# A change to a kernel

A Trainium2 kernel in Tile. Each change is traced through the code before it is run; then its result is given, and at the end why.

## The inputs

From the reference program:

~~~python
D_MODEL = 1024
BATCH = 1
SEQ = 256
DEPTH = 2
N_A_LAYERS = DEPTH // 2
N_B_LAYERS = DEPTH - N_A_LAYERS
HEAD_DIM = 64
SB_HEADS = D_MODEL // HEAD_DIM
NSA_HEADS = D_MODEL // HEAD_DIM
NSA_KV_GROUPS = 4
NSA_HPG = NSA_HEADS // NSA_KV_GROUPS
CMP_LEN = 32
CMP_STRIDE = 16
CMP_HIDDEN = 256
SEL_LEN = 64
SEL_TOPK = 16
WINDOW = 512
D_FF = 4 * D_MODEL
ROPE_THETA = 500000.0
ROT_DIM = HEAD_DIM // 4
Q_BLOCK = 128
NORM_EPS = 1e-5
NEG = -1e30
FORCED_SCORE = 1e6
kernel_name = "yoco_stickbreaking_nsa_hybrid"
_drawn_inputs = setup_inputs
def setup_inputs(seed: int = 0) -> dict:
    key = jax.random.key(seed)
    ks = jax.random.split(key, 16)
    f32 = jnp.float32
    def w(k, shape, fan_in):
        return jax.random.normal(k, shape, f32) * fan_in ** -0.5
    x = jax.random.normal(ks[0], (BATCH, SEQ, D_MODEL), f32)
    norm_gain = 1.0 + 0.02 * jax.random.normal(ks[1], (DEPTH, 2, D_MODEL), f32)
    sb_w_qkv = w(ks[2], (N_A_LAYERS, D_MODEL, 3 * SB_HEADS * HEAD_DIM), D_MODEL)
    sb_w_o = w(ks[3], (N_A_LAYERS, SB_HEADS * HEAD_DIM, D_MODEL), SB_HEADS * HEAD_DIM)
    kv_norm = 1.0 + 0.02 * jax.random.normal(ks[4], (D_MODEL,), f32)
    nsa_w_kv = w(ks[5], (D_MODEL, 3 * 2 * NSA_KV_GROUPS * HEAD_DIM), D_MODEL)
    cmp_pos = 0.1 * jax.random.normal(ks[6], (2, CMP_LEN, HEAD_DIM), f32)
    cmp_w1 = w(ks[7], (2, CMP_LEN * HEAD_DIM, CMP_HIDDEN), CMP_LEN * HEAD_DIM)
    cmp_w2 = w(ks[8], (2, CMP_HIDDEN, HEAD_DIM), CMP_HIDDEN)
    nsa_w_q = w(ks[9], (N_B_LAYERS, D_MODEL, NSA_HEADS * HEAD_DIM + 3 * NSA_HEADS), D_MODEL)
    nsa_gate_b = 0.1 * jax.random.normal(ks[10], (N_B_LAYERS, 3 * NSA_HEADS), f32)
    nsa_w_o = w(ks[11], (N_B_LAYERS, NSA_HEADS * HEAD_DIM, D_MODEL), NSA_HEADS * HEAD_DIM)
    mlp_w1 = w(ks[12], (DEPTH, D_MODEL, D_FF), D_MODEL)
    mlp_w2 = w(ks[13], (DEPTH, D_FF, D_MODEL), D_FF)
    final_norm = 1.0 + 0.02 * jax.random.normal(ks[14], (D_MODEL,), f32)
    return {"x": x, "norm_gain": norm_gain, "sb_w_qkv": sb_w_qkv, "sb_w_o": sb_w_o,
            "kv_norm": kv_norm, "nsa_w_kv": nsa_w_kv, "cmp_pos": cmp_pos, "cmp_w1": cmp_w1,
            "cmp_w2": cmp_w2, "nsa_w_q": nsa_w_q, "nsa_gate_b": nsa_gate_b, "nsa_w_o": nsa_w_o,
            "mlp_w1": mlp_w1, "mlp_w2": mlp_w2, "final_norm": final_norm}
def setup_inputs(seed=0):
    import zlib
    import numpy as np
    out = dict(_drawn_inputs(seed))
    spreads = {}
    factors = {'kv_norm': 8.0, 'cmp_pos': 3.185, 'nsa_gate_b': 6.347, 'final_norm': 2.868}
    for name, (base, spread) in spreads.items():
        noise = np.random.default_rng([zlib.crc32(name.encode()), seed]).standard_normal(out[name].shape)
        drawn = base * np.exp(spread * noise) if base else spread * noise
        out[name] = __import__('jax').numpy.asarray(drawn.astype(out[name].dtype))
    for name, factor in factors.items():
        out[name] = (out[name] * factor).astype(out[name].dtype)
    return out
~~~

## The kernel

This version passes the check below. Parts that the changes do not touch are left out, as marked.

~~~python
from contextlib import ExitStack
import concourse.bass as bass
import concourse.tile as tile
from concourse import mybir
from concourse._compat import with_exitstack
F32 = mybir.dt.float32
F32R = mybir.dt.float32r
BF16 = mybir.dt.bfloat16
AF = mybir.ActivationFunctionType
OP = mybir.AluOpType
AX = mybir.AxisListType
P = 128
D = 1024
T = 2
NK = D // P
NH = 16
DH = 64
NP = NH // 2
NG = 4
NC = 15
DFF = 4096
NFC = 16
NGN = 6
NV = 4
EPS = 1e-5
NEG = -1e30
GELU_C = 2.0 * 0.7978845608028654
FEWER = tuple(range(2, 14))
C_ID, C_CA, C_CAP, C_ANY, C_COS, C_SIN, C_BLK, C_PW, C_END = (
    0, 128, 256, 640, 642, 674, 706, 710, 711)
SEG = P + 1
ROW = 3 * SEG
INS = (
# ... lines 34 to 38 left out
NSA = (
# ... lines 40 to 54 left out
def hybrid_kernel(ctx, tc, x, xca, xcb, eye, gcols, gfin, wqk, wva, wvb, wo0, wkv, wq, wg, rot, wo1, w1, w2, cw1, cw2, cpos, gate_b, cmask, consts, out):
    nc = tc.nc
    cp = ctx.enter_context(tc.tile_pool(name="cp", bufs=1))
    wp = ctx.enter_context(tc.tile_pool(name="wp", bufs=3))
    sp = ctx.enter_context(tc.tile_pool(name="sp", bufs=2))
    ps = ctx.enter_context(tc.tile_pool(name="ps", bufs=4, space=bass.MemoryType.PSUM))
    nc.scalar.preload_act_table_set("natural_log_exp_and_others")
    def f32(a):
        return a.bitcast(F32)
    def big(shape, dt, name):
        return cp.tile(shape, dt, tag="e", name=name, bufs=3)
    def pair(shape, name):
        return cp.tile([P, 2, *shape], F32R, tag="x", name=name, bufs=2)
    def bank(name, dt=F32):
        return ps.tile([P, 512], dt, tag="a", name=name, bufs=4)
    def bank2(name):
        return ps.tile([P, 512], F32, tag="z", name=name, bufs=4)
    stream = []
    def feed(src, n, plain=False):
        stream.append((src, n, plain))
        return len(stream) - 1
    made, raws = [], {}
    ahead = [0]
    cur, at = [-1], [0, 0]
    mixed = {}
    sums = []
    def fetch():
        while ahead[0] < len(stream) and stream[ahead[0]][2]:
            ahead[0] += 1
        if ahead[0] < len(stream):
            j = ahead[0]
            src, n, _ = stream[j]
            raws[j] = big([P, n], F32, "raw") if j == NV - 1 else wp.tile([P, n], F32, tag="raw", name="raw", bufs=4)
            if j in mixed:
                nc.sync.dma_start(raws[j][:, 0:1536], src[:, 512:2048])
            elif j >= NV:
                nc.sync.dma_start(raws[j], src)
            ahead[0] += 1
    def v_load(j, a, b):
        q = 2 * j + a // D
        src = wva[4 * j + a // 512] if q < 3 else wvb[q - 3]
        nc.sync.dma_start(raws[j][:, a:b], src)
    pinned = [False]
    def dve(ins):
        if pinned[0]:
            tc.keep_in_program_order(ins)
    def cast(dh, dl, src, r):
        nc.scalar.copy(dh[:, r], src[:, r])
        dve(nc.vector.tensor_sub(dl[:, r], src[:, r], f32(dh[:, r])))
    owed = []
    def split(pin=False):
        j, c = at
        src, n, plain = stream[j]
        if plain:
            made.append([wp.tile([P, n], F32, tag=f"w{a}", name="wc", bufs=3) for a in "hl"])
            for a in range(2):
                nc.sync.dma_start(made[j][a], src[a])
            at[:] = (j + 1, 0)
            return
        if c == 0:
            made.append((wp.tile([P, n], F32R, tag="wh", name="wh", bufs=3),
                         wp.tile([P, n], F32R, tag="wl", name="wl", bufs=3)))
        if j in mixed:
            h, lo = made[j]
            raw = raws[j]
            tx, th, tl = mixed[j]
            t = tx.rearrange("p a q -> p (a q)")
            if c == 0:
                cast(h, lo, raw, slice(0, 1536))
                at[:] = (j, 1024)
            else:
                dve(nc.vector.tensor_add(tx[:, 2], tx[:, 1], raw[:, 0:512]))
                dve(nc.vector.tensor_add(tx[:, 3], tx[:, 2], raw[:, 1024:1536]))
                fetch()
                for r in (slice(0, D), slice(D, 2 * D)):
                    owed.append((th, tl, t, r))
                at[:] = (j + 1, 0)
            return
        m = n // 4 if j < 2 else n // 2
        r = slice(c, c + m)
        h, lo = made[j]
        ins = nc.scalar.copy(h[:, r], raws[j][:, r])
        if pin:
            tc.keep_in_program_order(ins)
        dve(nc.vector.tensor_sub(lo[:, r], raws[j][:, r], f32(h[:, r])))
        at[:] = (j, c + m) if c + m < n else (j + 1, 0)
        if c + m == n:
            fetch()
    def pay(k=1):
        for _ in range(min(k, len(owed))):
            cast(*owed.pop(0))
            if len(owed) % 2 == 0 and sums:
                for part in sums.pop(0)():
                    part()
    def W(i, n=None, keep=None):
        while at[0] < i or at[0] == i and n is not None and at[1] < n or at[0] == i and n is None:
            split()
        cur[0] = max(cur[0], i if keep is None else keep)
        return made[i]
    def step(k=1, end=None, pin=False):
        for _ in range(k):
            if at[0] < min(cur[0] + 3, end or len(stream)):
                split(pin)
    i_v = [feed(None, 2 * D) for j in range(NV)]
    i_qk = [feed(wqk[p], 2048) for p in range(NP)]
    i_o0 = [[feed(wo0[n, i], 2048) for n in range(2)] for i in range(2)]
    def feed_mlp(layer):
        wa, wb = [], []
        for c in range(NFC):
            wa.append(feed(w1[layer, c], 2048))
            if 0 < c < NFC - 1:
                wb.append(feed(w2[layer, c - 1], 2048))
        return wa, wb + [feed(w2[layer, c], 2048) for c in (NFC - 2, NFC - 1)]
    i_m = [feed_mlp(0)]
    i_kv, i_c, i_q, i_o1 = [{} for _ in range(3)], [{}, {}], {}, [{}, {}]
    for f, *a in NSA:
        if f == "kv":
            i_kv[a[0]][a[1]] = feed(wkv[a[0], a[1]], 2048)
        elif f == "cw" and a[1] == 0:
            i_c[a[0]] = feed(cw1[a[0]], 2048, True)
        elif f == "q" and a[1] == 0:
            i_q[a[0]] = feed(wq[a[0]], 2048)
        elif f == "o" and a[1] not in i_o1[a[0]]:
            i_o1[a[0]][a[1]] = feed(wo1[a[1], a[0]], 2048)
    i_m.append(feed_mlp(1))
    strict = [False]
    def pe(ins):
        if strict[0]:
            tc.keep_in_program_order(ins)
    def mm3(o, a, b, first, last):
        pe(nc.tensor.matmul(o, a[0], b[0], start=first, stop=False, skip_group_check=True))
        pe(nc.tensor.matmul(o, a[0], b[1], start=False, stop=False, skip_group_check=True))
        pe(nc.tensor.matmul(o, a[1], b[0], start=False, stop=last, skip_group_check=True))
    def mm(o, a, b, first, last):
        pe(nc.tensor.matmul(o, a, b, start=first, stop=last, skip_group_check=True))
    def tr(o, a):
        pe(nc.tensor.transpose(o, a, ident))
    def wide(o, a, xt, k, part, first, last):
        if part == 0:
            mm(o, a[0], xt[2][:, k, :, :], first, False)
        else:
            mm(o[:, 0:T * P], a[1], xt[0][:, k, :], False, last)
    def tok(xt, k, t):
        return xt[0][:, k, t * P:(t + 1) * P], xt[1][:, k, t * P:(t + 1) * P]
    def both(xt, k):
        return xt[0][:, k, :], xt[1][:, k, :]
    def cut(hl, a, b):
        return hl[0][:, a:b], hl[1][:, a:b]
    zero = cp.tile([P, 512], BF16, name="zero")
    nc.vector.memset(zero, 0.0)
    ident = cp.tile([P, P], F32, name="ident")
    hres = [cp.tile([P, D], F32, name=f"hres{t}") for t in range(T)]
    gc = cp.tile([P, NGN * NK], F32, name="gc")
    cst = cp.tile([P, C_END], F32, name="cst")
    cbf = cp.tile([P, 2 * P], BF16, name="cbf")
    ident_b, cam_b = cbf[:, 0:P], cbf[:, P:2 * P]
    ident_r = cp.tile([P, P], F32R, name="ident_r")
    cmb = cp.tile([P, 3 * P], BF16, name="cmb")
    npow = cst[:, C_PW:C_PW + 1]
    def var_of(parts_):
        ss = sp.tile([P, 2], F32, name="ss")
        for i, src in enumerate(parts_):
            sq = sp.tile([P, D], F32, name="sq", tag="y")
            tc.keep_in_program_order(
                nc.scalar.activation(sq[:, 0:src.shape[1]], src, AF.Square, accum_out=ss[:, i:i + 1]))
        v = sp.tile([P, 1], F32, name="v", bufs=4)
        if len(parts_) == 2:
            nc.vector.tensor_add(ss[:, 0:1], ss[:, 0:1], ss[:, 1:2])
        nc.vector.tensor_scalar(v, ss[:, 0:1], 1.0 / D, EPS, op0=OP.mult, op1=OP.add)
        return v
    def rstd_of(*parts_):
        r = sp.tile([P, 1], F32, name="r", bufs=4)
        nc.gpsimd.tensor_tensor(r, var_of(parts_), npow, op=OP.pow)
        return r
    def xt_tr(half, bk=bank2):
        pt = [bk(f"pt{b}").rearrange("p (j q) -> p j q", j=2) for b in range(2)]
        for b in range(2):
            for j in range(2):
                k = 4 * half + 2 * j + b
                for t in range(T):
                    nc.tensor.transpose(pt[b][:, j, t * P:(t + 1) * P], hres[t][:, k * P:(k + 1) * P], ident)
        return pt
    def xt_evac(pt, half, gi, xt):
        for j in range(2):
            for b in range(2):
                k = 4 * half + 2 * j + b
                g = gc[:, gi * NK + k:gi * NK + k + 1]
                nc.scalar.activation(xt[0][:, k, :], pt[b][:, j, :], AF.Copy, scale=g)
                nc.vector.scalar_tensor_tensor(xt[1][:, k, :], pt[b][:, j, :], g, f32(xt[0][:, k, :]),
                                               op0=OP.mult, op1=OP.subtract)
    def xt_tiles(tag):
        xp = cp.tile([P, NK, 2, T * P], F32R, tag="x", name=f"x{tag}", bufs=2)
        return xp[:, :, 0, :], xp[:, :, 1, :], xp
    def o_evac(oT, po, p):
        nc.scalar.copy(oT[0][:, p, :], po[:, 0:T * P])
        nc.vector.tensor_sub(oT[1][:, p, :], po[:, 0:T * P], f32(oT[0][:, p, :]))
    def res(n, t, a, r=None, c=slice(0, 512)):
        hv = hres[t][:, n * 512 + c.start:n * 512 + c.stop]
        a = a[:, c]
        if r is None:
            nc.vector.tensor_add(hv, a, hv)
        else:
            nc.vector.scalar_tensor_tensor(hv, a, r, hv, op0=OP.mult, op1=OP.add)
    def out_proj(oT, idx, hooks):
        acc = [[None, None], [None, None]]
        order = [(0, n, kk) for ks in (range(3), range(3, 4)) for n in range(2) for kk in ks]
        order += [(1, 0, 0), (1, 0, 1), (1, 0, 2), (1, 1, 0), (1, 0, 3), (1, 1, 1), (1, 1, 2), (1, 1, 3)]
        for q, (i, n, kk) in enumerate(order):
# ... lines 263 to 266 left out
            if q in (0, 2, 4, 6, 8, 10, 12, 14):
                step(pin=q >= 7)
            k = 4 * i + kk
            for t in range(T):
# ... lines 271 to 276 left out
    def mlp(layer, gi, xt, mid, late, ap):
        wa, wb = i_m[layer]
        tps = [pair([2 * D], "tp"), ap.tile([P, 2, 2 * D], F32R, name="tq", bufs=1)]
        def sum_up(i):
            j = wb[FEWER[i]]
            src = stream[j][0]
            tx = big([P, 4, 512], F32, "tx")
            parts_ = (lambda: nc.gpsimd.dma_start(tx[:, 0:2], src[:, 0:512][:, None, :].to_broadcast([P, 2, 512])),
                      lambda: nc.gpsimd.dma_start(tx[:, 0:2], src[:, 512:1536].rearrange("p (a q) -> p a q", a=2),
                                                  accum_op=OP.add))
            mixed[j] = tx, tps[i % 2][:, 0], tps[i % 2][:, 1]
            return parts_
        for c in FEWER:
            mixed[wb[c]] = None
        sums[:] = [lambda i=i: sum_up(i) for i in range(len(FEWER))]
        bank_of = {}
        last_few = FEWER[-1]
        plain = ((2, 1, 0, 512), (2, 3, 0, 1536), (4, 0, 0, 512), (4, 2, 0, 1536),
                 (5, 0, 0, 0), (5, 2, 0, 1024), (3, 4, 0, 0), (3, 5, 0, 1024))
        fewer = ((1, 1, 0, 0), (2, 3, 0, 1024), (3, 7, 0, 512), (5, 5, 1, 0),
                 (7, 4, 1, 512), (6, 6, 1, 1024), (4, 2, 1, 1536))
        def product(m, a, kind, o, hT, c, q=slice(0, 512), o_bank=None, first=False):
            w = W(wb[c])
            if kind:
                pay(len(owed))
                w = mixed[wb[c]][1:]
            if o_bank is None:
                first = m not in bank_of
                if first:
                    bank_of[m] = bank(f"acc{m}") if 2 <= m <= 5 else zs[{1: 1, 6: 3, 7: 2}[m]]
                o_bank = bank_of[m]
            mm3(o_bank[:, q], (hT[0][:, a, :], hT[1][:, a, :]), cut(w, o + q.start, o + q.stop), first,
                c == NFC - 1 or c == last_few and m in (1, 6, 7))
        def second(c, hT, part):
            ps_ = fewer if c in FEWER else plain
            for e in (ps_[:4], ps_[4:], ps_[4:6], ps_[6:])[part]:
                product(*e, hT, c)
        zs = []
        def begin(c, keep=None):
            w = W(wa[c], keep=keep)
            pu = [bank2(f"pu{f}") for f in range(2)]
            begun[c] = w, pu
            if c < 2:
                products(c, [(f, k, i) for k in range(NK // 2) for f in range(2) for i in range(2)])
        begun = {}
        parts = {}
        def products(c, ks):
            w, pu = begun[c]
            for j, (f, k, i) in enumerate(ks):
                if j % 16 == 0 and (c or j):
                    step()
                wide(pu[f], cut(w, k * 256 + f * P, k * 256 + (f + 1) * P), xt, k, i, k == 0, k == NK - 1)
                if k == NK - 1 and i:
                    evac(c, f, pu[f])
        def evac(c, f, pu):
            if c not in parts:
                parts[c] = ap.tile([P, 2, 512], F32, name="mr", bufs=1), ap.tile([P, 512], F32, name="mu")
            r, u = parts[c]
            with tc.high_priority(offset=300):
                nc.scalar.copy(r[:, f, :], pu)
            if f:
                dve(nc.vector.tensor_add(u.rearrange("p (f q) -> p f q", f=2), r[:, :, 0:256], r[:, :, 256:512]))
        def hidden(c, between=lambda i: None):
            r, u = parts.pop(c)
            few = c in FEWER
            uv = u.rearrange("p (f q) -> p f q", f=2)
            dve(nc.vector.scalar_tensor_tensor(uv, uv, 0.0, rb[:, None, :].to_broadcast([P, 2, T * P]), op0=OP.max, op1=OP.mult))
            hx = ap.tile([P, 8, P], F32, name="hx")
            nc.scalar.activation(hx[:, 0:4, :].rearrange("p a q -> p (a q)"), u, AF.Square)
            between(0)
            hh = ap.tile([P, 8, P], F32R, name="hh", bufs=3)
            hl = ap.tile([P, 8, P], F32R, name="hl", bufs=3)
            if few:
                dve(nc.vector.tensor_sub(hx[:, 4:6], hx[:, 0:1].to_broadcast([P, 2, P]), hx[:, 1:3]))
                dve(nc.vector.tensor_sub(hx[:, 6], hx[:, 5], hx[:, 1]))
                dve(nc.vector.tensor_add(hx[:, 7], hx[:, 3], hx[:, 6]))
                r = slice(1, 8)
            else:
                dve(nc.vector.tensor_sub(hx[:, 4:6], hx[:, 1:4:2], hx[:, 0:4:2]))
                r = slice(0, 6)
            nc.scalar.copy(hh[:, r], hx[:, r])
            between(1)
            dve(nc.vector.tensor_sub(hl[:, r], hx[:, r], f32(hh[:, r])))
            return hh, hl
        def fold():
            c0, c1 = slice(0, 512), slice(512, 1024)
            y = sp.tile([P, D], F32, name="fold", tag="y")
            u2, u3 = y[:, c0], y[:, c1]
            nc.scalar.copy(u2, bank_of[1])
            nc.vector.tensor_add(hres[1][:, c0], bank_of[1], hres[1][:, c0])
            nc.vector.tensor_add(u2, bank_of[6], u2)
            nc.vector.tensor_sub(u3, u2, bank_of[7])
            nc.vector.tensor_sub(hres[1][:, c1], hres[1][:, c1], u2)
            nc.vector.tensor_add(hres[0][:, c0], hres[0][:, c0], u3)
            nc.vector.tensor_sub(hres[0][:, c1], hres[0][:, c1], u3)
        begin(0)
        pt = xt_tr(1, bank)
        begin(1)
        xt_evac(pt, 1, gi, xt)
        strict[0] = True
        rest = [(f, k, i) for f in range(2) for i in range(2) for k in range(NK // 2, NK)]
        held = []
        rb = ap.tile([P, T * P], F32, name="rb", bufs=1)
        rs_ = [rstd_of(hres[t]) for t in range(T)]
        for two in zip(*[sums.pop(0)() for _ in range(3)]):
            for part in two:
                tc.keep_in_program_order(part())
        products(0, rest)
        products(1, rest[:8])
        pr = bank("pr")
        for t in range(T):
            mm(pr[:, t * P:(t + 1) * P], rs_[t].to_broadcast([P, P]), ident, t == 0, True)
        with tc.high_priority(offset=300):
            nc.scalar.copy(rb, pr[:, 0:T * P])
            first_two = [(0, hidden(0))]
        products(1, rest[8:])
        z1 = begun[1][1]
        with tc.high_priority(offset=300):
            first_two.append((1, hidden(1)))
        begin(2, wb[0])
        z0 = begun[2][1]
        zs += [z0[0], z0[1], z1[0], z1[1]]
        products(2, [(f, k, i) for f in range(2) for i in range(2) for k in range(NK)])
        prev = 2, hidden(2)
        for it in first_two:
            for i in range(2):
                step()
                second(*it, i)
        done = None
        for c in range(3, NFC):
            pinned[0] = c < NFC - 1
            pu = [zs[0], zs[2]] if c == 3 else [zs[0], zs[0]]
            keep = wb[done[0]] if done and done[0] not in FEWER else None
            begun[c] = W(wa[c], keep=keep), pu
            products(c, [(0, k, i) for i in range(2) for k in range(NK)])
            if done:
                step()
                second(*done, 1 if c < NFC - 1 else 2)
            W(wa[c])
            pay(2)
            products(c, [(1, k, i) for i in range(2) for k in range(NK)])
            if c < NFC - 1:
                W(wb[c - 1])
                prev_ = prev
                prev = c, hidden(c, lambda i: step())
                second(*prev_, 0)
                done = prev_
                if c == NFC - 2:
                    late()
            else:
                second(*done, 3)
                held.append(prev)
                prev = c, hidden(c)
                fold()
        pinned[0] = False
        held.append(prev)
        strict[0] = False
        def hook(i, t, n, q, a):
            res(n, t, a, None, q if q.start else slice(0, 512))
            if t == 0 and n == 1:
                res(1, 1, a)
            mid(i, t, n, q)
        whole = slice(0, 512)
        by_n = [(t, n, whole) for n in range(2) for t in range(T)]
        by_t = [(t, n, whole) for t in range(T) for n in range(2)][:-1] + [(1, 1, slice(0, 256)), (1, 1, slice(256, 512))]
        which = {(0, 0): plain[2:4], (0, 1): plain[4:6], (1, 0): plain[0:2], (1, 1): plain[6:8]}
        order = by_t if layer else by_n
        for t, n, q in order[:3]:
            step()
            for e in which[t, n]:
                product(*e, held[0][1], held[0][0], q)
        for i, (t, n, q) in enumerate(order):
            es = which[t, n]
            own = bank2("accq") if q.start else None
            for c, hT in held[i < 3:]:
                for e in es:
                    product(*e, hT, c, q, own if own is not None else bank_of[e[0]], own is not None and c == held[0][0] and e is es[0])
            hook(i, t, n, q, own if own is not None else bank_of[es[0][0]])
    def layer0(ap):
        warm = bank2("warm")
        for i in range(9):
            mm(warm, zero[:, 0:P], zero, True, True)
        xt = xt_tiles("a")
        v = big([P, T, D], F32, "v0")
        pv = [[bank(f"pv{t}{n}") for n in range(2)] for t in range(T)]
        def v_proj(k):
            j, kk = divmod(k, 2)
            for n in range(2):
                w = W(i_v[j], kk * D + (n + 1) * 512)
                if n == 0:
                    step(2 if k > 2 else 1, NV if k < 6 else len(stream))
                for t in range(T):
                    mm3(pv[t][n], tok(xt, k, t), cut(w, kk * D + n * 512, kk * D + (n + 1) * 512),
                        k == 0, k == NK - 1)
        xin = big([P, NK, T * P], F32, "xin")
        def x_load(k, m):
            nc.sync.dma_start(xin[:, k:k + m, :].rearrange("p k q -> p (k q)"), xca[k] if m == 1 else xcb)
        def x_cut(k, m):
            for k in range(k, k + m):
                g = gc[:, k:k + 1]
                if k == 0:
                    nc.vector.tensor_scalar(xt[0][:, k, :], xin[:, k, :], g, None, op0=OP.mult)
                else:
                    nc.scalar.activation(xt[0][:, k, :], xin[:, k, :], AF.Copy, scale=g)
                nc.vector.scalar_tensor_tensor(xt[1][:, k, :], xin[:, k, :], g, f32(xt[0][:, k, :]),
                                               op0=OP.mult, op1=OP.subtract)
        for j in range(NV):
            fetch()
        nc.scalar.dma_start(gc, gcols)
        x_load(0, 1)
# ... lines 487 to 502 left out
        craw = ap.tile([P, 3 * P], F32, name="craw", bufs=1)
# ... lines 504 to 515 left out
        go_on = ap.tile([P, 2 * ROW], BF16, name="go_on", bufs=1)
# ... lines 517 to 522 left out
        rbq = ap.tile([P, 2, T * P], F32, name="rbq", bufs=1)
        pr = bank2("pr")
        for t in range(T):
            mm(pr[:, t * P:(t + 1) * P], rstd[t].to_broadcast([P, P]), ident, t == 0, True)
        nc.vector.tensor_scalar(rbq[:, 0, :], pr[:, 0:T * P], 0.125, None, op0=OP.mult)
        nc.vector.tensor_copy(rbq[:, 1, :], pr[:, 0:T * P])
# ... lines 529 to 535 left out
        def proj(p, hooks={}):
            w = W(i_qk[p])
            qkT = ap.tile([P, 2, T * P], F32, name="qkT", bufs=3)
            for half in range(2):
                qk = bank("qk") if p else bank2("qk")
                for j in range(2 * NK):
                    if j == 0:
                        step()
                    for f in hooks.get(2 * NK * half + j, ()):
                        f()
# ... lines 546 to 548 left out
                lo = ap.tile([P, T * P], F32, name="qlo", bufs=2)
                o = qkT[:, half, :]
                with tc.high_priority(offset=300):
                    nc.scalar.copy(lo, qk[:, T * P:2 * T * P])
                    nc.vector.tensor_add(o, qk[:, 0:T * P], lo)
                    (nc.vector if half else nc.gpsimd).tensor_tensor(o, o, rbq[:, half], op=OP.mult)
            live[p] = qkT
        def scores(p):
# ... lines 557 to 559 left out
            for hd in range(2):
                r = slice(hd * DH, (hd + 1) * DH)
                mm(z[hd][:, 0:256], qT[r, P:2 * P], kT[r, :], True, False)
            for hd in range(2):
                r = slice(hd * DH, (hd + 1) * DH)
                mm(z[hd][:, 256:384], qT[r, 0:P], kT[r, 0:P], False, True)
            e = ap.tile([P, 2 * ROW], F32, name="sbe", bufs=3)
            nc.gpsimd.memset(e.rearrange("p (b c) -> p b c", b=6)[:, :, P:SEG], NEG)
# ... lines 568 to 572 left out
            s = ap.tile([P, 2 * ROW], F32, name="sbs", bufs=2)
            nc.scalar.activation(s, e, AF.Exp)
            nc.scalar.activation(s, s, AF.Ln, bias=1.0)
            nc.vector.tensor_tensor_scan(s[:, ::-1], s[:, ::-1], go_on[:, ::-1], 0.0, OP.add, OP.mult)
            nc.vector.tensor_sub(e, e, s)
            nc.scalar.activation(e, e, AF.Exp)
            live[p] = e
        def turn(p):
            e = live[p]
            at = ap.tile([P, 2, 384], F32, name="sbt")
            for hd in range(2):
                pt = bank2("pa")
                for i, b in enumerate((2, 0, 1)):
                    c = hd * ROW + b * SEG
                    nc.tensor.transpose(pt[:, i * P:(i + 1) * P], e[:, c:c + P], ident)
                with tc.high_priority(offset=300):
                    nc.scalar.copy(at[:, hd, :], pt[:, 0:384])
            live[p] = at
        def values(p):
            a = live.pop(p)
            po = bank2("po") if p >= NP - 3 else bank("po")
            for b in range(2):
                for hd in range(2):
                    r = slice(hd * DH, (hd + 1) * DH)
                    cs = slice(p * P + hd * DH, p * P + (hd + 1) * DH)
                    q = (slice(0, 256), slice(256, 384))[b]
                    mm(po[r, b * P:2 * P], v[:, b, cs], a[:, hd, q], b == 0, b == 1)
            with tc.high_priority(offset=300):
                o_evac(oT, po, p)
        do = {"S": scores, "T": turn, "V": values}
        def inside(n):
            h = {}
            for m, k, f, p in INS:
                if m == n:
                    h.setdefault(k, []).append(lambda f=f, p=p: do[f](p))
            return h
        for n in range(NP):
            proj(n, inside(n))
        xn = xt_tiles("n")
        out_proj(oT, i_o0, {**inside(NP), 15: [lambda: xt_evac(xt_tr(0), 0, 1, xn)]})
        return xn
    def nsa(xk, pt0, ap):
        gbs = ap.tile([P, 48], F32, name="gbs")
        nc.scalar.dma_start(gbs, gate_b.to_broadcast([P, 48]))
        pos = ap.tile([P, 2, 16], F32, name="pos")
        nc.scalar.dma_start(pos, cpos)
        cw2s = ap.tile([P, 2, 2, DH], F32, name="cw2s")
        nc.scalar.dma_start(cw2s, cw2)
        cs = ap.tile([P, 2, T * P], F32, name="cs")
        nc.scalar.dma_start(cs, rot)
        graw = ap.tile([P, NK, 48], F32, name="graw", tag="pT", bufs=2)
        nc.scalar.dma_start(graw, wg)
        wgp = ap.tile([P, NK, 2, 48], F32R, name="wgp", tag="pT", bufs=2)
        nc.scalar.copy(wgp[:, :, 0, :], graw)
        nc.vector.tensor_sub(wgp[:, :, 1, :], graw, f32(wgp[:, :, 0, :]))
        raw = big([P, 2, 4, T * P], F32, "kv0")
        bt0 = big([P, 16, DH], F32, "bt")
        kT = big([P, 2, 2, 2, T * P], F32, "kT")
        rb = ap.tile([P, T * P], F32, name="rb")
        vs = [ap.tile([P, 2, 256], F32, name=f"vs{t}") for t in range(T)]
# ... lines 633 to 636 left out
        def swap_halves(a, b):
            nc.sync.dma_start(b[DH:P], a[0:DH])
            nc.sync.dma_start(b[0:DH], a[DH:P])
        def kv_proj(n, i):
# ... lines 641 to 643 left out
            for kk in range(4):
                if n == 0 and i == 0 and kk == 2:
                    pts.append(xt_tr(1))
                    xt_evac(pts[1], 1, 4, xk)
                if kk % 2 == 0:
                    step()
                k = 4 * i + kk
                if n == 2:
# ... lines 652 to 654 left out
                for c in range(4):
                    o = kk * 512 + c * P
                    mm3(pk[n][c // 2][:, c % 2 * 256:c % 2 * 256 + 256], cut(w, o, o + P), both(xk, k),
                        k == 0 and c % 2 == 0, k == NK - 1)
            if n == 0 and i == 0:
                rstd.extend([rstd_of(hres[t]) for t in range(T)])
            if i == 0:
# ... lines 662 to 665 left out
        def scales():
            pr = bank2("pr")
            for t in range(T):
                mm(pr[:, t * P:(t + 1) * P], rstd[t].to_broadcast([P, P]), ident, t == 0, True)
            nc.scalar.copy(rb, pr[:, 0:T * P])
            for c in range(2):
                nc.vector.tensor_tensor(raw[:, 0, 2 * c:2 * c + 2], pk[0][c].rearrange("p (a q) -> p a q", a=2),
                                        rb[:, None, :].to_broadcast([P, 2, T * P]), op=OP.mult)
            swap_halves(raw[:, 0], raw[:, 1])
            nc.gpsimd.tensor_tensor(cs, cs, rb[:, None, :].to_broadcast([P, 2, T * P]), op=OP.mult)
        def rotate(out, src, sign, eng):
            x = ap.tile([P, 2, T * P], F32, name="qx", tag="qx", bufs=2)
            nc.vector.stream_shuffle(x, src, swap)
            eng.tensor_tensor(out, src, cs[:, 0:1, :].to_broadcast([P, 2, T * P]), op=OP.mult)
            sn = cs[:, 1:2, :].to_broadcast([P, 2, T * P])
            if sign > 0:
                nc.vector.tensor_tensor(x, x, sn, op=OP.mult)
                nc.vector.tensor_add(out, out, x)
            else:
                nc.vector.scalar_tensor_tensor(x, x, -1.0, sn, op0=OP.mult, op1=OP.mult)
                nc.vector.tensor_sub(out, x, out)
        def keys_rot(br):
            ku = ap.tile([P, 2, T * P], F32, name="ku", tag="qx", bufs=2)
            nc.scalar.copy(ku, pk[1][br].rearrange("p (a q) -> p a q", a=2))
            rotate(kT[:, 0, br], ku, 1, nc.gpsimd)
            swap_halves(kT[:, 0, br], kT[:, 1, br])
        pools = {"a": bank, "z": bank2}
        M = NG * NC
# ... lines 694 to 696 left out
        def gather(c):
            bt = bt0 if c == 0 else ap.tile([P, 16, DH], F32, name="bt", tag="pT", bufs=2)
            nc.gpsimd.memset(bt[:, :, M:DH], 0.0)
            b = bt[:, :, 0:M].rearrange("p j (g n) -> p j g n", g=NG)
            for hf in range(2):
                for par in range(2):
                    r = slice(hf * DH, (hf + 1) * DH)
                    base = raw[r, int(par != hf), 2 * c, hf:hf + 1]
                    win = bass.AP(tensor=base.tensor, offset=base.offset,
                                  ap=[list(base.ap[0]), [256, 2], [2, 16], [16, NC]])
                    pb = pos[r, c, :][:, None, :, None].to_broadcast([DH, 2, 16, NC])
                    dst = b[r, :, par::2, :].rearrange("p j g n -> p g j n")
                    nc.vector.tensor_tensor(dst, win, pb, op=OP.add)
            blk[c] = bt
        def cw_proj(c, i):
            nonlocal ph
            if c == 0 and i == 0:
                ph = bank("ph")
            w = W(i_c[c])[i]
            for jj in range(8):
                if jj % 4 == 0:
                    step()
                j, r = 8 * i + jj, slice(jj % 2 * DH, (jj % 2 + 1) * DH)
                mm(ph[r, c * 256:(c + 1) * 256], blk[c][:, j, :], w[:, jj * 256:(jj + 1) * 256], c == 0 and j < 2, j > 13)
        gates = ap.tile([P, T, 48], F32, name="gates")
        def gate_proj():
            pg = bank2("pg")
            for k in range(NK):
                mm(pg[0:96, 0:T * P], wgp[:, k].rearrange("p a c -> p (a c)"), xq[0][:, k, :], k == 0, False)
                mm(pg[0:48, 0:T * P], wgp[:, k, 0, :], xq[1][:, k, :], False, k == NK - 1)
            gT = ap.tile([96, T * P], F32, name="gT", tag="pe", bufs=6)
            nc.scalar.copy(gT, pg[0:96, 0:T * P])
            live["gT"] = gT
        def gate_turn():
            pg = bank2("pgt")
            gT = live.pop("gT")
            for t in range(T):
                pe(nc.tensor.transpose(pg[:, t * 96:(t + 1) * 96], gT[:, t * P:(t + 1) * P], ident[0:96, 0:96]))
            g2 = ap.tile([P, T, 96], F32, name="g2", tag="pe", bufs=6)
# ... lines 736 to 740 left out
            nc.scalar.activation(gates, gates, AF.Exp, scale=-1.0)
            nc.vector.tensor_scalar(gates, gates, 1.0, None, op0=OP.add)
            nc.vector.reciprocal(gates, gates)
            nc.vector.tensor_tensor(gates[:, :, 0:NH], gates[:, :, 0:NH],
# ... lines 745 to 747 left out
        def q_proj(g, half, hooks={}):
# ... lines 749 to 752 left out
            for k in range(4 * half, 4 * half + 4):
                if k % 4 == 0:
                    step()
                for f in hooks.get(k, ()):
                    f()
                for j in range(2):
                    mm3(pq[:, j * 256:(j + 1) * 256], cut(w, k * 256 + j * P, k * 256 + (j + 1) * P), both(xq, k),
                        k == 0 and j == 0, k == NK - 1)
            if half:
                pq = live.pop(("q", g)).rearrange("p (j q) -> p j q", j=2)
                nc.scalar.activation(qu[:, g], pq, AF.Copy, scale=0.125)
        def q_rot(g, eng="p"):
            rotate(qr[:, g], qu[:, g], -1, nc.gpsimd if eng == "p" else nc.vector)
        xq = xt_tiles("q")
        def tokens_q(half):
            xt_evac(pts[half], half, 2, xq)
        fold = ap.tile([P, M], F32, name="fold")
        nc.gpsimd.tensor_add(fold, ident[:, 0:M], ident[:, DH:DH + M])
        def gelu():
            hs = sp.tile([P, 512], F32, name="hs", tag="y")
            nc.scalar.copy(hs, ph)
            live["h"] = hs
        def cmp_hid(bk="a"):
            hs = live.pop("h")
            hx = pools[bk]("pht")[:, 0:4 * M]
            for j in range(4):
                mm(hx[:, j * M:(j + 1) * M], hs[:, j * P:(j + 1) * P], fold, j == 0, True)
            hu = ap.tile([P, 4 * M], F32, name="hu")
            nc.scalar.activation(hu, hx, AF.Square, scale=0.044715 ** 0.5)
            nc.vector.scalar_tensor_tensor(hu, hu, 1.0, hx, op0=OP.add, op1=OP.mult)
            nc.vector.tensor_scalar(hu, hu, -25.0, None, op0=OP.max)
            nc.scalar.activation(hu, hu, AF.Exp, scale=-GELU_C)
            nc.scalar.activation(hu, hu, AF.Ln, bias=1.0)
            nc.scalar.activation(hu, hu, AF.Exp, scale=-1.0)
            nc.vector.tensor_mul(hu, hu, hx)
            hv = sp.tile([P, 2 * NG, 4, 16], F32, name="hv", tag="y")
            nc.gpsimd.memset(hv[:, :, :, NC:16], 0.0)
            nc.scalar.copy(hv[:, :, :, 0:NC], hu[:, 2 * M:4 * M].rearrange("p (g n) -> p g n", n=NC)[:, :, None, :]
                           .to_broadcast([P, 2 * NG, 4, NC]))
            live["hid"] = hu[:, 0:2 * M].rearrange("p (e m) -> p e m", e=2), hv
        def cmp_kv():
            hidT, hv = live.pop("hid")
            pc = bank("pkc")
            for e in range(2):
                mm(pc[:, 0:M], w2d[:, e].rearrange("p a d -> p (a d)"), hidT[:, e, :], e == 0, e == 1)
            for hf in range(2):
                r = slice(hf * DH, (hf + 1) * DH)
                nc.vector.tensor_copy(kcb[r, :, 16 * hf:16 * hf + NC], pc[r, 0:M].rearrange("p (g n) -> p g n", g=NG))
            pvc = bank("pvc")
            half = [slice(g % 2 * DH, g % 2 * DH + DH) for g in range(NG)]
            for gp in range(2):
                for e in range(2):
                    for g in (2 * gp, 2 * gp + 1):
                        mm(pvc[half[g], g * DH:(g + 1) * DH], hv[:, e * NG + g].rearrange("p r n -> p (r n)"), cw2s[:, 1, e, :],
                           gp == 0 and e == 0, e == 1)
            for g in range(NG):
                nc.vector.tensor_tensor(vcb[half[g], g], pvc[half[g], g * DH:(g + 1) * DH][:, None, :].to_broadcast([DH, 4, DH]),
                                        cst[half[g], C_BLK:C_BLK + 4][:, :, None].to_broadcast([DH, 4, DH]), op=OP.mult)
        def cmp_scores(hf, bk="z"):
            pc = pools[bk]("pss")
            for i in range(4):
                p = 4 * hf + i
                mm(pc[32 * i:32 * i + 32, 0:T * P], kcb[:, p // 2, :], qu[:, p // 2, p % 2, :], True, False)
            mm(pc[:, 0:T * P], cmb[:, 0:P], cmb[:, P:3 * P], False, True)
            sT = ap.tile([P, T * P], F32, name="sT")
            nc.scalar.copy(sT, pc[:, 0:T * P])
            live["sT", hf] = sT
        def cmp_probs(hf, bk="z"):
# ... lines 821 to 826 left out
            mx = ap.tile([P, n], F32, name="cmx")
            nc.vector.tensor_reduce(mx, pv, axis=AX.X, op=OP.max)
            full = ap.tile([P, n, 16], F32, name="ce", bufs=2)
# ... lines 830 to 834 left out
            sm = ap.tile([P, n], F32, name="csm")
# ... lines 836 to 841 left out
        def cmp_tr(hf, bk="z"):
            pt = pools[bk]("pct")
            e = live.pop(("c", hf))
            for t in range(T):
                tr(pt[:, t * P:(t + 1) * P], e[:, 8 * t:8 * t + 8, :].rearrange("p h n -> p (h n)"))
            nc.scalar.copy(pcT[:, hf, :], pt[:, 0:T * P])
        kcb = ap.tile([P, NG, 32], F32, name="kcb")
        nc.gpsimd.memset(kcb, 0.0)
        w2d = ap.tile([P, 2, 2, DH], F32, name="w2d")
        nc.gpsimd.tensor_copy(w2d, cw2s[:, 0, :, None, :].to_broadcast([P, 2, 2, DH]))
        vcb = ap.tile([P, NG, 4, DH], F32, name="vcb")
        pcT = ap.tile([P, NG // 2, T * P], F32, name="pcT")
        nc.gpsimd.memset(vcb, 0.0)
        nmask = ap.tile([P, 2 * P], F32, name="nmask")
        nc.gpsimd.memset(nmask[:, 0:P], 0.0)
        nc.gpsimd.tensor_scalar(nmask[:, P:2 * P], cst[:, C_CA:C_CA + P], -1.0, None, op0=OP.mult)
        def scores(p, bks="zzzz"):
# ... lines 859 to 865 left out
            nm = ap.tile([P, 2, T, 2], F32, name="nm", bufs=2)
            rs = ap.tile([P, 2, T, 2], F32, name="rs", bufs=3)
            pes = [ap.tile([P, 768], F32, name="pe", bufs=6) for hd in range(2)]
# ... lines 869 to 878 left out
        def weights(p):
            rs, pes = live.pop(("s", p))
            nc.vector.reciprocal(rs, rs)
            gh = gates.rearrange("p t (c h) -> p h t c", c=3)[:, 2 * p:2 * p + 2, :, 1:3]
            nc.vector.tensor_tensor(rs, rs, gh, op=OP.mult)
            for t in (1, 0):
                for hd in range(2):
                    n = P * (t + 1)
                    sv = (pes[hd][:, 512:768], pes[hd][:, 0:512])[t].rearrange("p (b k) -> p b k", b=2)
                    nc.gpsimd.tensor_tensor(sv, sv, rs[:, hd, t, :][:, :, None].to_broadcast([P, 2, n]), op=OP.mult)
            live["e", p] = pes
        def turn(p, bks="aaa"):
            pes = live.pop(("e", p))
            pT = ap.tile([P, 12 * P], F32, name="pT", bufs=2)
# ... lines 893 to 924 left out
        def o_proj(i, n, kk):
            w = W(i_o1[i][n])
            if kk % 2 == 0:
                step()
            k = 4 * i + kk
            for t in range(T):
                if k == 0:
                    acc[n, t] = bank(f"acc{t}{n}")
                mm3(acc[n, t], tok(oT, k, t), cut(w, kk * 512, (kk + 1) * 512), k == 0, k == NK - 1)
        def residual(n, t):
            res(n, t, acc[n, t])
        xn = None
        def tokens_n():
            nonlocal xn
            xn = xt_tiles("n")
            xt_evac(xt_tr(0), 0, 3, xn)
# ... lines 941 to 949 left out
    def scoped(f, name, *a, bufs=2):
        with tc.tile_pool(name=name, bufs=bufs) as ap:
            return f(*a, ap)
    xn = scoped(layer0, "l0")
    nxt = []
    def to_nsa(i, *_):
        if i == 2:
            nxt.append(xt_tiles("k"))
            nxt.append(xt_tr(0))
            xt_evac(nxt[1], 0, 4, nxt[0])
    scoped(mlp, "m0", 0, 1, xn, to_nsa, lambda: None)
    xn = scoped(nsa, "l1", *nxt, bufs=1)
    ssq = [sp.tile([P, 3], F32, name=f"ssq{t}", bufs=1) for t in range(T)]
    ys = []
    def final_tiles():
        ys.append(big([P, D], F32, "gf"))
        nc.sync.dma_start(ys[0], gfin.to_broadcast([P, D]))
        for t in range(T):
            ys.append(big([P, 2, D], F32, f"ys{t}"))
    def finish(i, t, n, q):
# ... lines 970 to 982 left out
        r = sp.tile([P, 1], F32, name="r", bufs=4)
# ... lines 984 to 1012 left out
def _cmask():
    import numpy as np
    c = np.zeros((P, 3 * P), np.float32)
    n = np.arange(NC)
    c[0:NC, 0:P] = np.arange(P)[None, :] % 16 == n[:, None]
    c[0:NC, P:3 * P] = np.where(n[:, None] * 16 + 31 <= np.arange(T * P)[None, :], 0.0, NEG)
    return c
# ... lines 1020 to 1022 left out
    def cont(v):
        return np.ascontiguousarray(v)
    def blocks(w, nk, cw):
        k, n = w.shape
        return cont(w.reshape(k // (nk * P), nk, P, n // cw, cw).transpose(3, 0, 2, 1, 4)
                    .reshape(n // cw, k // (nk * P), P, nk * cw))
# ... lines 1029 to 1067 left out
def kernel(**inputs):
# ... lines 1069 to 1074 left out
    for name, a in _layout(inputs).items():
        arrays[f"in_{name}"] = a
        args.append(nc.dram_tensor(f"in_{name}", a.shape, _mybir.dt.from_np(a.dtype), kind="ExternalInput").ap())
    args.append(nc.dram_tensor("out_0", (T * P, D), F32, kind="ExternalOutput").ap())
# ... lines 1079 to 1083 left out
~~~

## The check

Each version is built for the chip and then run in the instruction-level simulator with its race detector on. The run must end, and the outputs must be finite and agree with the reference within bounds. A version can fail by a data race, a semaphore race, a deadlock, NaN or inf, wrong values, a read of memory that it has not written, or a refusal by the build. The simulator fills memory that was never written with NaN and refuses most reads of bytes that still belong to an earlier tile. Tile gives a tile its slot at its first write; tiles of one tag take their slots in the order in which the code first writes them, while other ready work may be reordered; a deadlock over slots is found when the kernel is built. The race detector takes semaphore waits and drains, with what follows from them, as order. Queue order serves between TensorE's matmuls and transposes, except in the row-tile case below; on another engine it does not order a compute instruction's write after an earlier compute instruction's read, whatever the distance. It also counts as data races, when nothing orders them, two engines on one PSUM bank and 32-partition quadrant, reads included; two matmuls from different row tiles of one tiling mode into one bank and quadrant; and two Pool instructions in which different Q7 cores both read or both write the same 16 partitions, the cores being counted from each operand's start partition. A wait on an engine's compute instruction covers its earlier compute instructions. Most reads of SBUF or PSUM bytes last written under another tensor's name are refused, padding included.

## Change 1, to the kernel above

~~~diff
--- before.py
+++ after.py
@@ -98,11 +98,14 @@
     def dve(ins):
         if pinned[0]:
             tc.keep_in_program_order(ins)
+    act = dve
     def cast(dh, dl, src, r):
-        nc.scalar.copy(dh[:, r], src[:, r])
-        dve(nc.vector.tensor_sub(dl[:, r], src[:, r], f32(dh[:, r])))
+        act(nc.scalar.copy(dh[:, r], src[:, r]))
+        return lambda: dve(nc.vector.tensor_sub(dl[:, r], src[:, r], f32(dh[:, r])))
     owed = []
     def split(pin=False):
+        begin_split(pin)()
+    def begin_split(pin=False):
         j, c = at
         src, n, plain = stream[j]
         if plain:
@@ -110,7 +113,7 @@
             for a in range(2):
                 nc.sync.dma_start(made[j][a], src[a])
             at[:] = (j + 1, 0)
-            return
+            return lambda: None
         if c == 0:
             made.append((wp.tile([P, n], F32R, tag="wh", name="wh", bufs=3),
                          wp.tile([P, n], F32R, tag="wl", name="wl", bufs=3)))
@@ -120,32 +123,40 @@
             tx, th, tl = mixed[j]
             t = tx.rearrange("p a q -> p (a q)")
             if c == 0:
-                cast(h, lo, raw, slice(0, 1536))
                 at[:] = (j, 1024)
-            else:
+                return cast(h, lo, raw, slice(0, 1536))
+            at[:] = (j + 1, 0)
+            def add():
                 dve(nc.vector.tensor_add(tx[:, 2], tx[:, 1], raw[:, 0:512]))
                 dve(nc.vector.tensor_add(tx[:, 3], tx[:, 2], raw[:, 1024:1536]))
                 fetch()
                 for r in (slice(0, D), slice(D, 2 * D)):
-                    owed.append((th, tl, t, r))
-                at[:] = (j + 1, 0)
-            return
+                    owed.append((j, th, tl, t, r))
+            return add
         m = n // 4 if j < 2 else n // 2
         r = slice(c, c + m)
         h, lo = made[j]
         ins = nc.scalar.copy(h[:, r], raws[j][:, r])
-        if pin:
+        if pin or pinned[0]:
             tc.keep_in_program_order(ins)
-        dve(nc.vector.tensor_sub(lo[:, r], raws[j][:, r], f32(h[:, r])))
         at[:] = (j, c + m) if c + m < n else (j + 1, 0)
-        if c + m == n:
-            fetch()
+        def rest():
+            dve(nc.vector.tensor_sub(lo[:, r], raws[j][:, r], f32(h[:, r])))
+            if c + m == n:
+                fetch()
+        return rest
+    def begin_pay():
+        low = cast(*owed.pop(0)[1:])
+        last = len(owed) % 2 == 0
+        def rest():
+            low()
+            if last and sums:
+                for part in sums.pop(0)():
+                    part()
+        return rest
     def pay(k=1):
         for _ in range(min(k, len(owed))):
-            cast(*owed.pop(0))
-            if len(owed) % 2 == 0 and sums:
-                for part in sums.pop(0)():
-                    part()
+            begin_pay()()
     def W(i, n=None, keep=None):
         while at[0] < i or at[0] == i and n is not None and at[1] < n or at[0] == i and n is None:
             split()
@@ -298,7 +309,7 @@
         def product(m, a, kind, o, hT, c, q=slice(0, 512), o_bank=None, first=False):
             w = W(wb[c])
             if kind:
-                pay(len(owed))
+                pay(sum(e[0] <= wb[c] for e in owed))
                 w = mixed[wb[c]][1:]
             if o_bank is None:
                 first = m not in bank_of
@@ -320,10 +331,10 @@
                 products(c, [(f, k, i) for k in range(NK // 2) for f in range(2) for i in range(2)])
         begun = {}
         parts = {}
-        def products(c, ks):
+        def products(c, ks, steps=True):
             w, pu = begun[c]
             for j, (f, k, i) in enumerate(ks):
-                if j % 16 == 0 and (c or j):
+                if steps and j % 16 == 0 and (c or j):
                     step()
                 wide(pu[f], cut(w, k * 256 + f * P, k * 256 + (f + 1) * P), xt, k, i, k == 0, k == NK - 1)
                 if k == NK - 1 and i:
@@ -333,17 +344,18 @@
                 parts[c] = ap.tile([P, 2, 512], F32, name="mr", bufs=1), ap.tile([P, 512], F32, name="mu")
             r, u = parts[c]
             with tc.high_priority(offset=300):
-                nc.scalar.copy(r[:, f, :], pu)
+                act(nc.scalar.copy(r[:, f, :], pu))
             if f:
                 dve(nc.vector.tensor_add(u.rearrange("p (f q) -> p f q", f=2), r[:, :, 0:256], r[:, :, 256:512]))
         def hidden(c, between=lambda i: None):
             r, u = parts.pop(c)
             few = c in FEWER
             uv = u.rearrange("p (f q) -> p f q", f=2)
+            between(0)
             dve(nc.vector.scalar_tensor_tensor(uv, uv, 0.0, rb[:, None, :].to_broadcast([P, 2, T * P]), op0=OP.max, op1=OP.mult))
             hx = ap.tile([P, 8, P], F32, name="hx")
-            nc.scalar.activation(hx[:, 0:4, :].rearrange("p a q -> p (a q)"), u, AF.Square)
-            between(0)
+            act(nc.scalar.activation(hx[:, 0:4, :].rearrange("p a q -> p (a q)"), u, AF.Square))
+            between(1)
             hh = ap.tile([P, 8, P], F32R, name="hh", bufs=3)
             hl = ap.tile([P, 8, P], F32R, name="hl", bufs=3)
             if few:
@@ -354,10 +366,33 @@
             else:
                 dve(nc.vector.tensor_sub(hx[:, 4:6], hx[:, 1:4:2], hx[:, 0:4:2]))
                 r = slice(0, 6)
-            nc.scalar.copy(hh[:, r], hx[:, r])
-            between(1)
+            act(nc.scalar.copy(hh[:, r], hx[:, r]))
+            between(2)
             dve(nc.vector.tensor_sub(hl[:, r], hx[:, r], f32(hh[:, r])))
+            between(3)
             return hh, hl
+        def between(c, low):
+            lows = [low]
+            def at_(i):
+                if i == 0:
+                    if c in FEWER:
+                        lows.append(begin_split())
+                    else:
+                        step()
+                elif i == 1:
+                    for f in lows:
+                        if f:
+                            f()
+                    sums_ = begin_split() if c in FEWER else lambda: None
+                    lows[:] = [sums_] + ([begin_split()] if c + 2 < NFC else [])
+                elif i == 2:
+                    lows.pop(0)()
+                else:
+                    for f in lows:
+                        f()
+                    if c in FEWER:
+                        pay()
+            return at_
         def fold():
             c0, c1 = slice(0, 512), slice(512, 1024)
             y = sp.tile([P, D], F32, name="fold", tag="y")
@@ -408,19 +443,23 @@
             pu = [zs[0], zs[2]] if c == 3 else [zs[0], zs[0]]
             keep = wb[done[0]] if done and done[0] not in FEWER else None
             begun[c] = W(wa[c], keep=keep), pu
-            products(c, [(0, k, i) for i in range(2) for k in range(NK)])
+            products(c, [(0, k, i) for i in range(2) for k in range(NK)], False)
+            if c < NFC - 1:
+                W(wa[c + 1])
+                if c == 3:
+                    pay()
+                low = begin_pay() if owed else None
+            else:
+                step()
             if done:
-                step()
                 second(*done, 1 if c < NFC - 1 else 2)
             W(wa[c])
-            pay(2)
-            products(c, [(1, k, i) for i in range(2) for k in range(NK)])
+            products(c, [(1, k, i) for i in range(2) for k in range(NK)], False)
             if c < NFC - 1:
                 W(wb[c - 1])
-                prev_ = prev
-                prev = c, hidden(c, lambda i: step())
-                second(*prev_, 0)
-                done = prev_
+                second(*prev, 0)
+                done = prev
+                prev = c, hidden(c, between(c, low))
                 if c == NFC - 2:
                     late()
             else:
~~~

### Trace

1. Hunks in order.
   - `act = dve`; `cast` now pins its ACT copy and returns the DVE subtraction as a closure. Touches `wh`/`wl`, `tps`.
   - `split` becomes `begin_split(pin)()`; the plain branch returns a no-op.
   - The mixed branch returns the `cast` closure or `add`; `owed` entries gain `j`. The ordinary branch returns `rest`.
   - `begin_pay` splits a payment into copy and remainder, the remainder also running `sums`.
   - `product` pays only entries with `e[0] <= wb[c]`.
   - `products` gains `steps`; `evac` and `hidden` pin ACT work; `between` is called four times.
   - New `between(c, low)` spreads splits through `hidden`.
   - The main loop calls `W(wa[c + 1])`, begins a payment early, and moves `second(*prev, 0)` before `hidden`.
   No shape, semaphore or pool size changes.

2. Stream positions. `feed_mlp` gives, relative to its first entry, a0=0, a1=1, b0=2, a2=3, b1=4, a3=5, b2=6, a4=7; so a_c = 2c-1 for c from 1 and b_c = 2c+2 up to b13=28, then a15=29, b14=30, b15=31. Mixed entries are b2 (6) to b13 (28).

3. State on reaching c=3. After `begin(2, wb[0])`, `at` is (4,0) and `cur` 2. `products(2)` still steps, twice, finishing b1. In `first_two` the product on b1 raises `cur` to 4, and the last `step()` splits half of a3 into a2's slot; every `products(2)` matmul came earlier. So `at` is (5,1024).

4. Trip c=3. `W(wa[3])` finishes a3. Products f=0 run. `W(wa[4])` splits b2 into b0's slot (readers `second(0, ...)`, earlier), runs `add`, owing two entries, then a4 into b1's slot (readers `second(1, ...)`, earlier). `pay()` converts columns 0:1024 of `th`,`tl`; `low = begin_pay()` copies 1024:2048 into `th`, leaving `tl` unwritten there.
   Does anything read that half of `tl` first? `second(*prev, 0)` takes `fewer[:4]`, whose only kind-1 entry is `(5, 5, 1, 0)`, columns 0:512. The other three, among them `(4, 2, 1, 1536)`, wait for part 1 at c=4. `low` runs at `between(1)` in c=3, so the bytes are written first.

5. `hidden(3)`. At i=0 `begin_split` takes b3 (8) into a3's slot; both halves of `products(3, ...)` precede it. At i=1 the list holds the payment remainder and b3's subtraction, in that order. Then `begin_split` returns `add` with `at` (9,0), and the next one copies the first half of a5 (9) into b2's slot.
   Are b2's readers over? They are the kind-0 entries, all three within `fewer[:4]`, issued by the moved `second(*prev, 0)`. Part 1 is all kind 1 and reads `mixed`. Moving the call ahead of `hidden` puts these readers before the pinned copy, which would otherwise have waited on a later matmul.
   At i=2 `add` runs and owes b3 twice. At i=3 a5's subtraction runs, then `pay()` does b3's first half. `wl` tiles are first written b3 then a5, matching their creation.

6. Middle trip c=4. `W(wa[5])` finishes a5 at (10,0). One entry is owed, so `begin_pay` empties the list and its `last` is True. `second(2, 1)` reads the complete b2 tiles; the count `e[0] <= wb[c]` is zero. `second(3, 0)` reads b3's paid half. `hidden(4)` splits b4 (10) into a4's slot and pays b4 into `tps[0]`, formerly b2's; `second(2, 1)` read that earlier in the same trip. At c=5 the early `begin_pay` writes b4's second half in `tps[0]` while `second(3, 1)` reads `tps[1]`: different tiles. The new earlier write therefore has no reader after it that wants old data.

7. Raw buffers: could a fetch overwrite raw bytes before a deferred read? `fetch()` for position j follows the closing subtraction in `rest`, or both additions in `add`; b3's `cast` subtraction is run at i=1, `add` at i=2. Four `raw` slots mean raw[12] follows raw[8]'s last reader. For `tx`, three `e` slots serve b2, b3, b4; `sum_up(3)` is called in `begin_pay`'s remainder after `low()`, the last read of b2's `tx`. `mixed[b5]` is thus set in trip 3 and first unpacked in trip 5.

8. Last trips. c=13: b13 (28) and half of a15 (29) are split, since 15 < 16. c=14: `W(wa[15])` completes 29; `low` is b13's second half. `second(13, 0)` runs; then `between` takes `step()` at i=0, with `cur` 29 allowing 30 into a14's slot, already read. At i=1 `low` runs, `sums` being empty, and 16 < 16 is false. At i=2 the no-op is popped; at i=3 nothing is left. `late()` then finds all `tx` reads issued. c=15: `pinned` is False, `step()` finishes b14, parts 2 and 3 use b13's paid halves, and `hidden(15)` uses the default `between`. No closure and no debt remains.

9. Is pinning ACT a deadlock? The ACT order in one trip is evac f0, a_{c+1}'s second half, payment, evac f1, b_c's copy, Square, a_{c+2}'s half, `hh` copy, payment. Each waits only on PE, DVE or DMA work written earlier. `mr` has one slot: evac f0 of the next trip waits on the addition after evac f1, earlier. `hh`/`hl` have three: hidden(c) takes the slot of c-3, whose part 1 ran at trip c-1. `mu` and `hx` are consumed inside `hidden`.

10. PSUM. At c=3 `pu` is `[zs[0], zs[2]]`. The moved `second(2, 0)` names m 1, 2, 3, 5, so only `zs[1]` among those banks, whose evac came in trip 2. `zs[2]` is first accumulated by m=7 at c=4, after the f1 evac. The PSUM page of the Trainium skill says `first_mm` clears the bits of the whole 2 KiB bank; here each accumulator in `bank_of` still gets its `start` once, on a whole-bank first product, since the `first` rule and the order of products are as before. Tile serialises evac and matmul on one bank.

11. Python and operands. `owed.pop(0)[1:]` hands four values to `cast`. `hidden`'s parameter shadows the outer `between` harmlessly. `low` is set on every trip that uses it. Closures bind per call. Each moved instruction keeps its engine and operands, so legality and space are unaffected.

12. Weighing: no fault emerged. The riskiest access is the first half of a5 written into b2's slot inside `hidden`, closed by `second(*prev, 0)` standing before `prev = c, hidden(c, between(c, low))`; next is the half-paid `tl`, closed by `fewer[3]` reading only columns 0:512. A residual doubt is how the builder combines pinned ACT order with `tc.high_priority`. The forecast is a pass.

Verdict before the run: it passes the check (chance of passing: 86 in 100).

### Result

The version passed the check. It also gave the right result on a Trainium2 chip.

## Why change 1 passed

A near version read memory that it had not written, or went out of bounds:

~~~text
RuntimeError: Attempt to read data for sbuf tensor tp_1155 (id: 134) accessed memory that's potentially conflicting with
  - oT_323 (line 67, id: 51)
~~~

From that version to this one:

~~~diff
--- before.py
+++ after.py
@@ -126,11 +126,12 @@
                 at[:] = (j, 1024)
                 return cast(h, lo, raw, slice(0, 1536))
-            dve(nc.vector.tensor_add(tx[:, 2], tx[:, 1], raw[:, 0:512]))
-            dve(nc.vector.tensor_add(tx[:, 3], tx[:, 2], raw[:, 1024:1536]))
-            fetch()
-            for r in (slice(0, D), slice(D, 2 * D)):
-                owed.append((j, th, tl, t, r))
             at[:] = (j + 1, 0)
-            return lambda: None
+            def add():
+                dve(nc.vector.tensor_add(tx[:, 2], tx[:, 1], raw[:, 0:512]))
+                dve(nc.vector.tensor_add(tx[:, 3], tx[:, 2], raw[:, 1024:1536]))
+                fetch()
+                for r in (slice(0, D), slice(D, 2 * D)):
+                    owed.append((j, th, tl, t, r))
+            return add
         m = n // 4 if j < 2 else n // 2
         r = slice(c, c + m)
@@ -383,8 +384,8 @@
                         if f:
                             f()
-                    lows[:] = [begin_split()] if c + 2 < NFC else []
+                    sums_ = begin_split() if c in FEWER else lambda: None
+                    lows[:] = [sums_] + ([begin_split()] if c + 2 < NFC else [])
                 elif i == 2:
-                    if c in FEWER:
-                        begin_split()
+                    lows.pop(0)()
                 else:
                     for f in lows:
@@ -446,4 +447,6 @@
             if c < NFC - 1:
                 W(wa[c + 1])
+                if c == 3:
+                    pay()
                 low = begin_pay() if owed else None
             else:
~~~

The easiest place to break is a payment split in two: `begin_pay()` issues only the ACT copy into `th`, and the subtraction into `tl` waits for `between` at i=1. In trip 3 `second(*prev, 0)` now stands before `hidden`, and its fourth entry `(5, 5, 1, 0)` reads columns 0:512 of both b2 tiles. Two lines keep this right: `if c == 3:` and `pay()`. They finish columns 0:1024, so the deferred `low` covers only 1024:2048, first read in trip 4.

The near version lacked them. There `low = begin_pay()` took the first half. The payment in `product` then served the entry still owed, the second half, so `tl[:, 0:512]` was read before any instruction wrote it. b2 uses `tps[0]`, named `tp`, in a slot of tag `x`; the message reports a read of `tp_1155` meeting bytes of `oT_323`. It names no instruction, but in the near version's code this product is the only read of `tps[0]` that stands before the first write of the bytes it reads. The other lines that differ mend a second fault, which the message does not report: at i=2 the near version called `begin_split()` and dropped the subtraction it returned, in trip 3 that of the first half of a5 into `wl`. The deciding rule is the check's: most reads of bytes still belonging to an earlier tile are refused, and this matmul's is one of them.

From trip 4 on, `pay()` at i=3 of the previous trip has finished the first half. The kernel before the change was protected by `pay(len(owed))`, which ran each copy and its subtraction together before the read.

The trace in hindsight. The forecast was right. Step 4 decided it: it asked whether the half of `tl` left to `low` is read too early, and found that part 0 of `fewer` needs only columns 0:512, already converted by `pay()`. That is the line the near version lacked. Recounted: stream positions, slot reuse, the payments of trips 3 and 4, and the tail at trips 13 to 15. Step 12's doubt about pinned ACT order combined with `tc.high_priority` is settled for this version by the passing build and run, and its result on the chip was right. No step rested on left-out lines.

To carry over. When a change splits a write into a begun part and a deferred part, run the first loop trip separately: check that every range read before the deferred part has already been written in full, since later trips may be covered by work the first trip lacks.
